# A change to a kernel

A Trainium2 kernel in raw Bass. Each change is traced through the code before it is run; then its result is given, and at the end why.

## The inputs

From the reference program:

~~~python
D_MODEL = 1024
BATCH = 1
SEQ = 512
DEPTH = 2
HEAD_DIM = 64
ROPE_THETA = 10000.0
NORM_EPS = 1e-6
BLOCK = 128
A_HEADS = 6
IDX_HEADS = 8
IDX_DIM = 64
TOPK_MAX = 256
B_GROUPS = ((128, 1), (512, 4), (2048, 16))
B_HEADS_PER_GROUP = 4
B_HEADS = B_HEADS_PER_GROUP * len(B_GROUPS)
C_HEADS = 8
C_KV_HEADS = 2
C_WINDOW = 128
N_BRANCHES = 3
D_FF = 4 * D_MODEL
IN_WIDTHS = (A_HEADS * HEAD_DIM, HEAD_DIM, HEAD_DIM,
             IDX_HEADS * IDX_DIM, IDX_DIM, IDX_HEADS,
             B_HEADS * HEAD_DIM, B_HEADS * HEAD_DIM, B_HEADS * HEAD_DIM,
             C_HEADS * HEAD_DIM, C_KV_HEADS * HEAD_DIM, C_KV_HEADS * HEAD_DIM,
             N_BRANCHES * D_MODEL)
IN_WIDTH = sum(IN_WIDTHS)
CTX_LEN = 256
GRID_W = 64
FOURIER_WIDTH = D_MODEL // 4
N_FOURIER_HEADS = 4
FOURIER_HEAD_DIM = FOURIER_WIDTH // N_FOURIER_HEADS
V_HEAD_DIM = 64
QK_NOPE_DIM = 64
QK_ROPE_DIM = 32
QK_HEAD_DIM = QK_NOPE_DIM + QK_ROPE_DIM
MLA_WIDTH = N_MLA_HEADS * V_HEAD_DIM
N_MOD = 6
def setup_inputs(seed=0):
    out = dict(first_inputs(seed))
    for name, value in second_inputs(seed + 1).items():
        if name != "x":
            out[name + "_2"] = value
    return out
def setup_inputs(seed=0):
    import zlib
    import numpy as np
    out = dict(_drawn_inputs(seed))
    spreads = {}
    factors = {'idx_k_norm': 3.43,
     'sinks': 8.0,
     'ctx_2': 3.958,
     'g_mix_2': 8.0,
     'b_fourier_2': 8.0,
     'g_q_a_2': 8.0,
     'g_kv_a_2': 8.0,
     'g_ffn_2': 6.681,
     'b_dw_2': 6.765,
     'g_final_2': 2.822}
    for name, (base, spread) in spreads.items():
        noise = np.random.default_rng([zlib.crc32(name.encode()), seed]).standard_normal(out[name].shape)
        drawn = base * np.exp(spread * noise) if base else spread * noise
        out[name] = __import__('jax').numpy.asarray(drawn.astype(out[name].dtype))
    for name, factor in factors.items():
        out[name] = (out[name] * factor).astype(out[name].dtype)
    return out
~~~

## The kernel

This version passes the check below. Parts that the changes do not touch are left out, as marked.

~~~python
from contextlib import ExitStack
import numpy as np
import concourse.bass as bass
from concourse import mybir
P = 128
F32 = mybir.dt.float32
F32R = mybir.dt.float32r
I32 = mybir.dt.int32
ACT = mybir.ActivationFunctionType
ALU = mybir.AluOpType
AX = mybir.AxisListType
D = 1024
# ... lines 13 to 15 left out
DEPTH = 2
HD = 64
# ... lines 18 to 36 left out
SL_A, SL_B, SL_BV, SL_C, SL_ADA, SL_MERGE, SL_WO, SL_MLP, SLABS1 = 0, 5, 11, 14, 18, 42, 62, 66, 98
ADA_SLABS = SL_MERGE - SL_ADA
# ... lines 39 to 48 left out
NORMS1 = 2
# ... lines 50 to 55 left out
def shape_constants():
# ... lines 57 to 66 left out
    half = HD // 2
    inv = (np.float32(10000.0) ** (-np.arange(half, dtype=np.float32) / np.float32(half))).astype(np.float32)
    inv = np.tile(inv, 4)[:, None]
    sign = np.where((np.arange(P) // half) % 2 == 0, -1.0, 1.0).astype(np.float32)[:, None]
# ... lines 71 to 84 left out
SLAB_BASE2 = DEPTH * SLABS1
SLABS_ALL = DEPTH * (SLABS1 + SLABS2)
# ... lines 87 to 99 left out
def slab2(l, c, i=0, step=0):
    return slab_of(SLAB_BASE2 + l * SLABS2 + c, 0, 0, i, step)
def pieces(l, both=None):
    lat, con = (0, T, 0), (1, TC, T)
    return (lat, con) if (l == 0 if both is None else both) else (lat,)
def win_steps(l):
# ... lines 106 to 108 left out
    for side, n, c0 in pieces(l, True):
        out.append(("norm", f"mix{l}{side}", KT, n, c0))
        if side == 0:
            out.append(("slab", 0))
        out += [("tile", c, side, n, c0) for c in order[0] if side == 0 or both(c)]
    out += [("split", 0), ("slab", 1)]
    out += [("tile", c, side, n, c0) for side, n, c0 in pieces(l, True) for c in order[1] if side == 0 or both(c)]
    out += [("split", 1)]
    for side, n, c0 in pieces(l):
        out.append(("norm", f"q{l}{side}", 3, n, c0))
        if side == 0:
            out.append(("slab", 2))
        out += [("tile", c, side, n, c0) for c in order[2]]
    out.append(("split", 2))
    for side, n, c0 in pieces(l, True):
        out.append(("norm", f"kv{l}{side}", 1, n, c0))
        if side == 0:
            out.append(("slab", 3))
        out.append(("tile", 6, side, n, c0))
    out.append(("split", 3))
    numbered = []
    for step in out:
# ... lines 131 to 137 left out
def norms2():
    k, n, out = (DEPTH * NORMS1 + 1) * KT, DEPTH * NORMS1 + 1, {}
# ... lines 140 to 196 left out
def two_stacks(nc, io, out):
    m, s = Names(), Names()
    with ExitStack() as ctx:
        at = 16512
        m.hT, at = place(nc, at, "hT", [P, KT, T])
        m.wst, at = place(nc, at, "wst", [P, 2, SLAB])
        m.whi, at = place(nc, at, "whi", [P, 2, SLAB], F32R)
        m.wlo, at = place(nc, at, "wlo", [P, 2, SLAB], F32R)
# ... lines 205 to 330 left out
        s.hi_ready, s.lo_ready = sem("hi_ready"), sem("lo_ready")
# ... lines 332 to 387 left out
        def hold(engine, sem, value):
            engine.wait_ge(sem, value)
            engine.sem_inc(s.held, 1)
        @block.sync
        def _(sp):
            sp.dma_start(m.sm1[:, :], io["small_1"]).then_inc(s.gain_in, 16)
            sp.dma_start(m.wst[:, 0, :], io["weights"][0]).then_inc(s.loaded[0], 16)
            for k in range(0, KT, 2):
                sp.dma_start(m.hT[:, k:k + 2, :], io["x_t"][:, k:k + 2, :]).then_inc(s.h_in[k // 2], 16)
            sp.dma_start(m.wst[:, 1, :], io["weights"][1]).then_inc(s.loaded[1], 16)
# ... lines 398 to 400 left out
            with sp.Fori(1, SLABS_ALL // 2) as i:
                for slot in range(2):
                    sp.wait_ge(s.hi_ready, 2 * i + slot + 1)
                    sp.wait_ge(s.lo_ready, 2 * i + slot + 1)
                    sp.dma_start(m.wst[:, slot, :],
                                 io["weights"][bass.ds(2 * i + slot, 1)].rearrange("a p n -> p (a n)")
                                 ).then_inc(s.loaded[slot], 16)
            sp.wait_ge(s.final_ready, 1)
            sp.dma_start(out, m.hT[:, :, :]).then_inc(s.out_done, 16)
            sp.wait_ge(s.out_done, 16)
        @block.gpsimd
        def _(pool):
            def stage(item, parity, g, tile_ap, row0, qb):
                if g == 0:
                    pool.wait_ge(s.s_done, item + 1)
                return nc.gpsimd.tensor_copy(
                    m.qs[row0:row0 + HD, parity, g, :],
# ... lines 418 to 427 stand in the diff
                        for par in range(2):
                            item = item0 + IT_IDX + (qb - 1) * IDX_HEADS + 2 * i + par
                            stage(item, par, 0, pick(m.IQ, i), par * HD, qb).then_inc(s.q_staged, 1)
                for qb in range(QB):
                    with pool.Fori(0, A_HEADS // 2) as i:
                        for par in range(2):
                            item = item0 + IT_A + qb * A_HEADS + 2 * i + par
                            stage(item, par, 0, pick(m.AQ, i), par * HD, qb).then_inc(s.q_staged, 1)
                for qb in range(QB):
                    with pool.Fori(0, B_HPG // 2) as i:
                        for par in range(2):
                            item = item0 + IT_B + qb * B_HPG + 2 * i + par
                            for g in range(3):
                                last = stage(item, par, g, pick(m.BQK, 2 * g + i), par * HD, qb)
                            last.then_inc(s.q_staged, 1)
                for qb in range(QB):
                    with pool.Fori(0, C_HEADS // 2) as i:
# ... lines 445 to 450 stand in the diff
                    for n, (qb, j, side) in enumerate(items2(l)):
                        item = item_base2(l) + len(items2(l)) * hg + n
                        hold(pool, s.s2_done, item + 1)
                        c = side * T + qb * P
                        nc.gpsimd.tensor_copy(m.qs2[0:QH, n % 2, :], m.Q4[0:QH, j, c:c + P]).then_inc(s.q2_staged, 1)
        @block.tensor
        def _(pe):
            def slab_split(slab):
                pe.wait_ge(s.hi_ready, slab + 3)
                pe.wait_ge(s.lo_ready, slab + 3)
            def columns_tile(bank, slot, kts, col, rh, rl, k0=0, late=()):
                for n, k in enumerate(kts):
                    for k_late, sem_, value in late:
                        if k == k_late:
                            pe.wait_ge(sem_, value)
                    w_hi = m.whi[:, slot, k * 256 + col:k * 256 + col + P]
                    w_lo = m.wlo[:, slot, k * 256 + col:k * 256 + col + P]
# ... lines 468 to 472 left out
            def tokens_tile(bank, slot, block_, col, n):
                for k in range(KT):
                    x_hi = m.xh[:, k, block_ * P:(block_ + 1) * P]
                    x_lo = m.xl[:, k, block_ * P:(block_ + 1) * P]
                    w_hi = m.whi[:, slot, k * 256 + col:k * 256 + col + n]
                    w_lo = m.wlo[:, slot, k * 256 + col:k * 256 + col + n]
# ... lines 479 to 547 left out
            pe.sem_inc(s.sq_used, 2)
            pe.sem_inc(s.s_done, 2)
            pe.sem_inc(s.t_done, 2)
            pe.sem_inc(s.pv_done, 2)
            for l in range(DEPTH):
                slab0, tile0, free0 = l * SLABS1, l * TILES1, l * FREES1
# ... lines 554 to 558 left out
                for sl in range(5):
                    slab_split(slab0 + SL_A + sl)
                    for t in range(1 if sl == 4 else 2):
                        bank_free(v)
                        late = [(k, s.x_ready, l * NORMS1 * KT + k + 1) for k in range(KT)] if v == FR_A else ()
                        done(columns_tile(v % 4, (SL_A + sl) % 2, range(KT), t * P, m.xh, m.xl, late=late))
                        if v == (3 if l == 0 else 0):
                            if l == 0:
                                pe.wait_ge(s.consts_in, 16)
                            norm_sums(l * NORMS1)
# ... lines 569 to 577 left out
                with pe.Fori(0, 3) as i:
                    for sl in range(2):
                        slab_split(slab0 + SL_B + 2 * i + sl)
                        for t in range(2):
                            bank_free(FR_B + 4 * i + 2 * sl + t)
                            done(columns_tile((FR_B + 2 * sl + t) % 4, (SL_B + sl) % 2, range(KT), t * P,
# ... lines 584 to 592 left out
                for sl in range(3):
                    slab_split(slab0 + SL_BV + sl)
                    for b in range(QB):
                        v = FR_BV + 4 * sl + b
                        bank_free(v)
                        done(tokens_tile(v % 4, (SL_BV + sl) % 2, b, 0, 256))
                for sl in range(2):
                    slab_split(slab0 + SL_C + sl)
                    for t in range(2):
                        v = FR_C + 2 * sl + t
                        bank_free(v)
                        done(columns_tile(v % 4, (SL_C + sl) % 2, range(KT), t * P, m.xh, m.xl))
                slab_split(slab0 + SL_C + 2)
                v = FR_C + 4
                bank_free(v)
                done(columns_tile(v % 4, (SL_C + 2) % 2, range(KT), 0, m.xh, m.xl))
                slab_split(slab0 + SL_C + 3)
                v = FR_C + 5
                bank_free(v)
                done(columns_tile(v % 4, (SL_C + 3) % 2, range(KT), 0, m.xh, m.xl))
# ... lines 613 to 629 left out
                def rows_of(i, slot):
                    pe.wait_ge(s.loaded[slot], 16 * ((l * SLABS1 + SL_ADA) // 2 + i + 1))
                    for k in range(KT):
                        last = pe.matmul(ps[5 + slot][0:2, 0:256], m.cs[:, k, :], m.wst[:, slot, k * 256:(k + 1) * 256],
# ... lines 634 to 655 left out
                for n, g in enumerate(groups):
                    def item(i, par, g=g, before=groups[n - 1], after=(groups + [None])[n + 1], n=n):
# ... lines 658 to 661 left out
                        elif after is not None:
# ... lines 663 to 687 left out
                with pe.Fori(0, 2) as jp:
                    for half in range(2):
                        for g in range(3):
                            c = SL_MERGE + 5 * half + g
                            slab_split(slab0 + c + 10 * jp)
                            for t in range(2):
                                u = 6 * half + 2 * g + t
                                pe.wait_ge(s.gate_free, l * 24 + 12 * jp + u + 1)
                                done(columns_tile(4 + u % 4, c % 2, range(KT), t * P, m.xh, m.xl))
                        c = SL_MERGE + 5 * half + 3
                        pe.wait_ge(s.ol_ready, (l + 1) * 9)
                        slab_split(slab0 + c + 10 * jp)
                        for b, (kts, k0) in enumerate((((0, 1, 2), 0), ((3, 4), 0), ((0, 1, 2, 3), 5))):
                            if b == 2:
                                c += 1
                                slab_split(slab0 + c + 10 * jp)
                            for t in range(2):
                                v = FR_MERGE + 6 * half + 2 * b + t
                                bank_free(v + 12 * jp)
                                done(columns_tile(v % 4, c % 2, kts, t * P, m.oh, m.ol, k0))
                hold(pe, s.m_ready, (l + 1) * KT - 2)
                with pe.Fori(0, 2) as i:
                    for sl in range(2):
                        slab_split(slab0 + SL_WO + 2 * i + sl)
                        for t in range(2):
                            v = FR_WO + 2 * sl + t
                            bank_free(v + 4 * i)
                            done(columns_tile(v % 4, (SL_WO + sl) % 2, range(KT), t * P, m.mh, m.ml,
                                              late=[(KT - 2, s.m_ready, (l + 1) * KT)] if t == 0 else ()))
                def up(q, i):
                    for sl in range(2):
                        slab_split(slab0 + SL_MLP + 8 * q + 2 * i + sl)
                        for t in range(2):
                            first = isinstance(q, int) and q == i == sl == t == 0
                            late = [(k, s.x_ready, (l * NORMS1 + 1) * KT + k + 1) for k in range(KT)] if first else ()
                            v = FR_MLP + 2 * sl + t
                            bank_free(v + 16 * q + 4 * i)
                            done(columns_tile(v % 4, (SL_MLP + sl) % 2, range(KT), t * P, m.xh, m.xl, late=late))
                            if first:
                                norm_sums(l * NORMS1 + 1)
                def down(q):
                    with pe.Fori(0, 2) as i:
                        for sl in range(2):
                            pe.wait_ge(s.acc_free, free0 + FR_MLP + 16 * q + 7 + 4)
                            late = [(KT - 1, s.acc_free, free0 + FR_MLP + 16 * q + 8 + 4)]
                            slab_split(slab0 + SL_MLP + 8 * q + 4 + 2 * i + sl)
                            for t in range(2):
                                v = FR_MLP + 8 + 2 * sl + t
                                bank_free(v + 16 * q + 4 * i)
                                done(columns_tile(v % 4, (SL_MLP + sl) % 2, range(KT), t * P, m.uh, m.ul,
# ... lines 738 to 745 left out
            norm_sums(DEPTH * NORMS1)
# ... lines 747 to 751 left out
            def columns2(bank, slot, kts, col, step, rh, rl, n, k0=0, late=()):
                for a, k in enumerate(kts):
# ... lines 754 to 756 left out
                    w_hi = m.whi[:, slot, k * step + col:k * step + col + P]
                    w_lo = m.wlo[:, slot, k * step + col:k * step + col + P]
# ... lines 759 to 777 left out
            pe.sem_inc(s.s2_done, 2)
            pe.sem_inc(s.t2_done, 2)
            pe.sem_inc(s.pv2_done, 2)
            for l in range(DEPTH):
# ... lines 782 to 787 left out
                for step in win_steps(l):
                    if step[0] == "slab":
# ... lines 790 to 801 left out
                with pe.Fori(0, 3) as hg:
# ... lines 803 to 818 left out
                    for blk in range(6):
                        b = bank2(tile, per * hg)
                        o = ps[b][:, 0:HG * VH]
                        wv = [w[:, slot, 0:512].rearrange("p (h d) -> p h d", h=HG)[:, :, VH:2 * VH]
                              for w in (m.whi, m.wlo)]
# ... lines 824 to 955 left out
        def _(act):
            def split(slab, slot, turn, tiles):
                act.wait_ge(s.loaded[slot], 16 * (turn + 1))
                if tiles is not None:
                    act.wait_ge(s.acc_ready, tiles)
                act.activation(m.whi[:, slot, :], m.wst[:, slot, :], ACT.Copy).then_inc(s.hi_ready, 1)
            def swap_halves(rope, tile_count, src, rows=P):
                if tile_count is not None:
# ... lines 964 to 1001 left out
            def mlp_slab(l, c, q, i):
                return l * SLABS1 + c + 8 * q + 2 * i, c % 2, l * (SLABS1 // 2) + c // 2 + 4 * q + i
            act.sem_inc(s.hi_ready, 2)
            act.sem_inc(s.of_ready, 2)
            act.sem_inc(s.t_copied, 2)
            act.sem_inc(s.r_ready, 2)
            act.sem_inc(s.t2_tail, 1)
            act.sem_inc(s.mh_ready, 1)
            split(0, 0, 0, None)
# ... lines 1011 to 1015 left out
            split(1, 1, 0, None)
# ... lines 1017 to 1024 left out
            for l in range(DEPTH):
                tile0, rope0, free0 = l * TILES1, l * ROPES1, l * FREES1
                def next_split(c, tiles, i=0, step=0):
                    split(*slab_of(c + 2, l, SLABS1, i, step), tile0 + tiles)
                norm(l * NORMS1)
                r = RP_A
                for sl, tiles, count in ((0, (0, 1), 2), (1, (2, 3), 4), (2, (4, 5), 6), (3, (6, 7), 8), (4, (), 9)):
# ... lines 1032 to 1034 left out
                    next_split(SL_A + sl, count)
                with act.Fori(0, 3) as i:
                    for sl in range(2):
# ... lines 1038 to 1041 left out
                        next_split(SL_B + sl, TL_B + 2 * sl + 2 + 4 * i, i, 2)
# ... lines 1043 to 1046 left out
                for sl in range(3):
                    next_split(SL_BV + sl, TL_BV + 4 * sl + 4)
                for t in range(4):
                    r = RP_C + t
                    swap_halves((rope0 + r, r % 2), tile0 + TL_C + t + 1, ps[(FR_C + t) % 4])
                    if t % 2:
                        next_split(SL_C + t // 2, TL_C + t + 1)
# ... lines 1054 to 1063 left out
                with act.Fori(0, ADA_SLABS // 2) as i:
                    for slot in range(2):
                        act.wait_ge(s.ada_used, l * ADA_SLABS + 2 * i + slot + 1)
                        act.sem_inc(s.hi_ready, 1)
                        act.sem_inc(s.lo_ready, 1)
                        act.activation(m.rows[0:2, slot, :], ps[5 + slot][0:2, 0:256], ACT.Copy
                                       ).then_inc(s.row_copied, 1)
                for sl in range(2):
                    split(*slab_of(SL_MERGE + sl, l, SLABS1), tile0 + TL_C + 9)
# ... lines 1073 to 1094 left out
                with act.Fori(0, 2) as jp:
                    for half in range(2):
                        t0 = TL_MERGE + 12 * half
                        for g in range(3):
                            for t in range(2):
                                u = 6 * half + 2 * g + t
                                act.wait_ge(s.gate_free, l * 24 + 12 * jp + u + 5)
                                act.activation(m.sg[:, 2 * g + t, :], m.sg[:, 2 * g + t, :], ACT.Sigmoid
                                               ).then_inc(s.sig_ready, 1)
                            next_split(SL_MERGE + 5 * half + g, t0 + 2 * g + 2 + 24 * jp, jp, 10)
                        next_split(SL_MERGE + 5 * half + 3, t0 + 10 + 24 * jp, jp, 10)
                        next_split(SL_MERGE + 5 * half + 4, t0 + 12 + 24 * jp, jp, 10)
                        for t in range(2):
                            act.wait_ge(s.mt_ready, l * 8 + 4 * jp + 2 * half + t + 2)
                            act.activation(m.mh[:, bass.ds(4 * jp + 2 * half + t, 1), :].rearrange("p a n -> p (a n)"),
                                           m.mt[:, t, :], ACT.Copy).then_inc(s.mh_ready, 1)
                for sl in range(4):
# ... lines 1112 to 1115 left out
                    next_split(SL_WO + sl, TL_WO + 2 * sl + 2)
                norm(l * NORMS1 + 1)
                for q in range(4):
                    with act.Fori(0, 2) as i:
                        for sl in range(2):
# ... lines 1121 to 1125 left out
                            split(*mlp_slab(l, SL_MLP + sl + 2, q, i), tile0 + TL_MLP + 2 * sl + 2 + 16 * q + 4 * i)
                    for sl in range(4):
# ... lines 1128 to 1133 left out
                        split(*slab_of(SL_MLP + 8 * q + 4 + sl + 2, l, SLABS1), tiles)
            norm(DEPTH * NORMS1)
# ... lines 1136 to 1139 left out
            def heads2(name, kt, n, dst, shift=None):
                k0 = NORMS2[name][0]
                for k in range(kt):
                    act.wait_ge(s.xn_ready, k0 + k + 1 - X_OFF)
                    src = m.xn2[:, (k0 + k) % 2, 0:n]
                    if shift is None:
# ... lines 1146 to 1151 left out
            act.wait_ge(s.sq_ready, (DEPTH * NORMS1 + 1) * KT)
# ... lines 1153 to 1156 left out
            act.sem_inc(s.exp2_ready, 2)
            act.sem_inc(s.ot2_copied, 2)
            act.sem_inc(s.ab_copied, 2)
            for l in range(DEPTH):
# ... lines 1161 to 1163 left out
                def next2(c, tiles, i=0, step=0):
                    if l == DEPTH - 1 and isinstance(i, int) and c + 2 >= SLABS2:
                        return
                    split(*slab2(l, c + 2, i, step), tiles)
                act.wait_ge(s.mod_ready, l + 1)
                t = tl["win"]
                for step in win_steps(l):
                    if step[0] == "tile":
                        t = step[1] + 1
                    elif step[0] == "split":
# ... lines 1174 to 1288 left out
        def _(dve):
            STT, TT, TS = nc.vector.scalar_tensor_tensor, nc.vector.tensor_tensor, nc.vector.tensor_scalar
            def split(slab, slot):
                dve.wait_ge(s.hi_ready, slab + 3)
                TT(m.wlo[:, slot, :], m.wst[:, slot, :], m.whi[:, slot, :].bitcast(F32), ALU.subtract
                   ).then_inc(s.lo_ready, 1)
            def rotate(rope, src, dests, cos, sin, rows=P, frees=None):
                dve.drain()
                dve.wait_ge(s.swap_ready, rope[0] + 1)
                xs = m.xs[0:rows, rope[1], :]
                ins = TT(m.xc[0:rows, :], src[0:rows, :], cos[0:rows, :], ALU.mult)
                if frees:
                    ins.then_inc(s.acc_free, frees)
                TT(xs, xs, sin[0:rows, :], ALU.mult)
                dve.drain()
                for r0, r1, dst in dests:
                    ins = TT(dst, m.xc[r0:r1, :], m.xs[r0:r1, rope[1], :], ALU.add)
                ins.then_inc(s.rope_done, 1)
            def col(buf, i):
                return buf[:, bass.ds(i, 1), :].rearrange("p a n -> p (a n)")
            def squares(h):
                dve.drain()
# ... lines 1311 to 1320 stand in the diff
                nc.vector.reciprocal(m.rstd[:, :], m.rstd[:, :])
                dve.drain()
            def tail(n, k, gain):
                dve.wait_ge(s.xh_ready, n * KT + k + 1)
                STT(m.xl[:, k, :], m.hT[:, k, :], m.sm1[:, gain + k:gain + k + 1], m.xh[:, k, :].bitcast(F32),
                    ALU.mult, ALU.subtract).then_inc(s.x_ready, 1)
            def attention(item0, soft0, pairs, segs, width, parts, normalize_before, sink=None):
                def item(i, par):
                    n = soft0 + 2 * i + par
                    dve.wait_ge(s.t_done, n + 1)
                    least = -TAKEN
                    nmax = m.nmax[:, par:par + 1]
                    hold(dve, s.s_done, item0 + 2 * i + par + 3)
                    if sink is not None:
                        least = m.S[:, par, width - 1:width]
                        nc.vector.tensor_copy(least, sink(par, i))
# ... lines 1337 to 1345 left out
                    if parts:
                        dve.sem_inc(s.max_ready, 1)
                    else:
                        ins.then_inc(s.max_ready, 1)
                        dve.drain()
                    dve.sem_inc(s.s_free, 1)
                for par in range(2):
                    item(0, par)
                normalize_before()
                with dve.Fori(1, pairs) as i:
                    for par in range(2):
                        item(i, par)
            def normalize(group, soft_end, heads, dst):
                dve.wait_ge(s.pv_done, soft_end + 2)
                nc.vector.reciprocal(m.rden[:, 0:heads], m.den[:, group % 2, 0:heads])
                dve.drain()
                TT(dst.rearrange("p (h d) -> p h d", d=HD),
# ... lines 1363 to 1369 stand in the diff
            dve.sem_inc(s.s_free, 2)
            dve.sem_inc(s.part_free, 3)
            dve.sem_inc(s.r_used, 2)
            dve.sem_inc(s.mt_ready, 1)
            dve.sem_inc(s.t2_copied, 1)
# ... lines 1375 to 1387 stand in the diff
            c2 = float(np.float32(np.round((TWO_PI - c1) * 2 ** 19) / 2 ** 19))
            c3 = float(np.float32(TWO_PI - c1 - c2))
            nc.vector.tensor_copy(m.ang[:, :], m.posi[:, :])
            dve.drain()
            TS(m.ang[:, :], m.ang[:, :], inv, None, ALU.mult)
            for which, dst in ((0, m.red), (1, m.ang)):
                dve.drain()
                TS(m.turns[:, :], m.ang[:, :], 1.0 / TWO_PI, 0.25 if which == 0 else 0.0, ALU.mult, ALU.add)
                dve.drain()
                TS(m.turns[:, :], m.turns[:, :], ROUND, -ROUND, ALU.add, ALU.add)
                dve.drain()
                STT(dst[:, :], m.turns[:, :], -c1, m.ang[:, :], ALU.mult, ALU.add)
                dve.drain()
                STT(dst[:, :], m.turns[:, :], -c2, dst[:, :], ALU.mult, ALU.add)
                dve.drain()
# ... lines 1403 to 1406 left out
                    dve.drain()
                TS(dst[:, :], dst[:, :], 3.1415925, -3.1415925, ALU.min, ALU.max).then_inc(s.angles, 1)
            TS(m.nsink[:, :], m.sm1[:, 42:58], -1.0, None, ALU.mult)
            dve.wait_ge(s.h_squared, KT)
            half = KT // 2
            while half > 1:
                TT(m.BQK[:, 0:half, :], m.BQK[:, 0:half, :], m.BQK[:, half:2 * half, :], ALU.add)
                dve.drain()
                half //= 2
            TT(m.sq[:, 1, :], m.BQK[:, 0, :], m.BQK[:, 1, :], ALU.add)
            dve.wait_ge(s.tables, 2)
            TS(m.sinT[:, :], m.sinT[:, :], sign, None, ALU.mult)
            dve.drain()
            for l in range(DEPTH):
                slab0, tile0, rope0 = l * SLABS1, l * TILES1, l * ROPES1
# ... lines 1422 to 1429 stand in the diff
                for sl in range(5):
                    if sl < 4:
                        for t in range(2):
                            tile = r
                            src = ps[(FR_A + tile) % 4]
                            if tile < 3:
                                dst = whole(m.AQ[:, tile, :])
                            elif tile == 3:
                                dst = [(0, HD, m.AK[0:HD, :]), (0, HD, m.AK[HD:P, :])]
                            else:
                                dst = whole(m.IQ[:, tile - 4, :])
                            if tile == 3:
                                dve.wait_ge(s.swap_ready, rope0 + r + 1)
                                TT(m.vT[HD:P, 0, :], src[HD:P, :], m.rstd[HD:P, :], ALU.mult)
                            rotate((rope0 + r, r % 2), src, dst, m.cosR, m.sinR, frees=1)
                            r += 1
                    if sl == 4:
                        dve.wait_ge(s.acc_ready, tile0 + 9)
                        TT(m.vT[HD:P, 1, :], ps[(FR_A + 8) % 4][HD:P, :], m.rstd[HD:P, :], ALU.mult
                           ).then_inc(s.vt_ready, 1)
                        TT(m.ikraw[0:HD, :], ps[(FR_A + 8) % 4][0:HD, :], m.rstd[0:HD, :], ALU.mult
                           ).then_inc(s.acc_free, 1)
                        dve.drain()
                        TT(m.iknorm[0:HD, :], m.ikraw[0:HD, :], m.ikraw[0:HD, :], ALU.mult).then_inc(s.ik_sq, 1)
                        dve.wait_ge(s.acc_ready, tile0 + 17)
                        turned = ps[(FR_A + 9) % 4][:, :].rearrange("p (j b d) -> p j b d", j=2, b=QB)
# ... lines 1456 to 1469 stand in the diff
                nc.vector.reciprocal(m.rik[0:HD, :], m.rik[0:HD, :])
                dve.drain()
                STT(m.iknorm[0:HD, :], m.ikraw[0:HD, :], m.sm1[0:HD, 40 + l:41 + l], m.rik[0:HD, :],
                    ALU.mult, ALU.mult).then_inc(s.ik_norm, 1)
                rotate((rope0 + RP_IK, RP_IK % 2), m.iknorm, [(0, HD, m.IK[0:HD, :]), (0, HD, m.IK[HD:P, :])],
                       m.cosT, m.sinT, HD)
                dve.wait_ge(s.rtok_done, l + 1)
                nc.vector.tensor_copy(m.rtok[:, :], ps[5][:, 0:QB])
                dve.drain()
                for sl in range(3):
                    for b in range(QB):
                        t = 4 * sl + b
# ... lines 1482 to 1493 stand in the diff
                dve.wait_ge(s.vt_ready, 2 * l + 2)
                dve.sem_inc(s.acc_free, 1)
                dve.wait_ge(s.acc_ready, tile0 + TL_C + 9)
                nc.vector.tensor_copy(m.VC[:, :, :].rearrange("p b n -> p (b n)"), ps[(FR_C + 6) % 4][:, :]
                                      ).then_inc(s.acc_free, 3)
                offs = {1: 0, 2: 256, 3: 640}
                dve.wait_ge(s.masks_in, 16)
                for qb in range(1, QB):
                    n = (qb + 1) * P
                    acc = m.MA[:, offs[qb]:offs[qb] + n]
                    nc.vector.tensor_copy(acc, m.masks[:, M_CAUSAL + 512 - n:M_CAUSAL + 512])
                    with dve.Fori(0, IDX_HEADS // 2) as i:
                        for par in range(2):
                            dve.drain()
                            dve.wait_ge(s.r_ready, l * IT_A + IT_IDX + (qb - 1) * IDX_HEADS + 2 * i + par + 3)
                            STT(acc, m.R[:, par, 0:n], m.IW[:, qb, bass.ds(2 * i + par, 1)], acc,
                                ALU.mult, ALU.add).then_inc(s.r_used, 1)
                for qb in range(1, QB):
                    n = (qb + 1) * P
                    acc = m.MA[:, offs[qb]:offs[qb] + n]
                    dve.drain()
                    with dve.Fori(0, TOPK // 8) as _i:
                        nc.vector.max(m.top8[:, :], acc)
                        dve.drain()
                        nc.vector.match_replace(acc, m.top8[:, :], acc, TAKEN)
                        dve.drain()
                    TS(acc, acc, 0.5 * TAKEN, NEG, ALU.is_gt, ALU.mult)
# ... lines 1521 to 1528 stand in the diff
                        n = (qb + 1) * P
                        near = P if qb == 0 else 2 * P
                        mk = lambda base, size, w: m.masks[:, base + size - w:base + size]
                        it0, sx0, heads, dst = ((IT_A, SX_A, A_HEADS, m.OA), (IT_B, SX_B, B_HPG, m.OB),
                                                (IT_C, SX_C, C_HEADS, m.OC))[branch]
                        sink, width = None, n
                        if branch == 0:
                            mask = mk(M_CAUSAL, 512, n) if qb == 0 else m.MA[:, offs[qb]:offs[qb] + n]
                            segs = lambda par: [(par, 0, n, mask)]
                        elif branch == 1:
                            width = near + 2 * n
                            segs = lambda par: [(0, 0, near, mk(M_B0, 256, near)), (1, near, n, mk(M_B1, 512, n)),
                                                (2, near + n, n, mk(M_B2, 512, n))]
                        else:
                            width = near + 1
                            segs = lambda par: [(par, 0, near, mk(M_C, 256, near))]
                            sink = lambda par, i: m.nsink[:, bass.ds(l * 8 + 4 * par + i, 1)]
                        before = (lambda args=last_group: normalize(*args)) if last_group else (lambda: None)
                        soft0 = l * SOFTS1 + sx0 + qb * heads
                        attention(l * ITEMS1 + it0 + qb * heads, soft0, heads // 2, segs, width, branch == 1, before,
                                  sink)
                        last_group = (branch * QB + qb, soft0 + heads, heads, dst[:, qb, :])
                normalize(*last_group)
                for j in range(9):
                    dve.wait_ge(s.oh_ready, l * 9 + j + 1)
                    TT(m.ol[:, j, :], m.of[:, j % 2, :], m.oh[:, j, :].bitcast(F32), ALU.subtract
                       ).then_inc(s.ol_ready, 1)
                with dve.Fori(0, 2) as jp:
                    for half in range(2):
                        for g in range(3):
                            for t in range(2):
                                u = 6 * half + 2 * g + t
# ... lines 1561 to 1567 stand in the diff
                                dve.drain()
                                dve.wait_ge(s.acc_ready, tile0 + TL_MERGE + 12 * half + 6 + 2 * b + t + 1 + 24 * jp)
                                if b == 0 and t == 0:
                                    dve.wait_ge(s.sig_ready, l * 24 + 12 * jp + 6 * half + 6)
                                if b == 0:
                                    dve.wait_ge(s.mh_ready, l * 8 + 4 * jp + 2 * half + 1)
                                    TT(m.mt[:, t, :], ps[v % 4][:, :], m.sg[:, t, :], ALU.mult).then_inc(s.acc_free, 1)
                                    continue
                                TT(m.mtmp[:, :], ps[v % 4][:, :], m.sg[:, 2 * b + t, :], ALU.mult
                                   ).then_inc(s.acc_free, 1)
                                dve.drain()
# ... lines 1579 to 1587 stand in the diff
                            TT(col(m.ml, k), m.mt[:, t, :], col(m.mh, k).bitcast(F32), ALU.subtract
                               ).then_inc(s.m_ready, 1)
                dve.drain()
                nc.vector.memset(m.sq[:, 1, :], 0.0)
                for sl in range(4):
                    for t in range(2):
                        j = 2 * sl + t
                        dve.wait_ge(s.acc_ready, tile0 + TL_WO + j + 1)
# ... lines 1596 to 1605 stand in the diff
                            for t in range(2):
                                n = l * 32 + 8 * q + 4 * i + 2 * sl + t
                                dve.wait_ge(s.acc_ready, tile0 + TL_MLP + 16 * q + 4 * i + 2 * sl + t + 1)
                                STT(m.ur[:, t, :], ps[(FR_MLP + 2 * sl + t) % 4][:, :], 0.0, m.rstd[:, :],
                                    ALU.max, ALU.mult).then_inc(s.relu_ready, 1)
                                dve.drain()
                                TT(m.us[:, t, :], m.ur[:, t, :], m.ur[:, t, :], ALU.mult)
                                dve.drain()
                                dve.wait_ge(s.uh_ready, n + 1)
# ... lines 1615 to 1621 stand in the diff
                    for sl in range(4):
                        for t in range(2):
                            j = 2 * sl + t
                            dve.wait_ge(s.acc_ready, tile0 + TL_MLP + 8 + 16 * q + j + 1)
                            h = m.hT[:, j, :]
                            TT(h, h, ps[(FR_MLP + j) % 4][:, :], ALU.add).then_inc(s.acc_free, 1)
                            if q == 3:
# ... lines 1629 to 1635 stand in the diff
            for k in range(KT):
                STT(m.hT[:, k, :], m.hT[:, k, :], m.sm1[:, 32 + k:33 + k], m.rstd[:, :], ALU.mult, ALU.mult)
            dve.drain()
            def norm2(name, kt, n, src, gain, shift=None, dst=None, width=D):
                k0, n0 = NORMS2[name]
                if summed(name):
                    dve.drain()
                    dve.sem_inc(s.sq_ready, kt)
                while later:
                    split(*later.pop())
                for k in range(0 if summed(name) else kt):
                    dve.wait_ge(s.sq_used, k0 + k + 1)
                    h = src(k)
                    TT(m.sq2[:, (k0 + k) % 2, 0:n], h, h, ALU.mult).then_inc(s.sq_ready, 1)
                dve.wait_ge(s.sq_used, k0 + kt + 2)
# ... lines 1651 to 1657 left out
                for k in range(kt):
                    if dst is None:
# ... lines 1660 to 1662 left out
                        normed(0)
                    if k + 1 < kt:
                        if k:
                            dve.wait_ge(s.x_ready, k0 + k - X_OFF)
                        normed(k + 1)
                    head, tail = dst
                    xn = m.xn2[:, (k0 + k) % 2, 0:n]
                    dve.wait_ge(s.xh_ready, k0 + k + 1 - X_OFF)
                    if shift is None:
                        last = TT(tail(k), xn, head(k).bitcast(F32), ALU.subtract)
                    else:
                        last = STT(tail(k), xn, shift(k), head(k).bitcast(F32), ALU.add, ALU.subtract)
                    last.then_inc(s.x_ready, 1)
                return last
            def x_pair(side):
# ... lines 1678 to 1683 stand in the diff
                tl = tiles2(l)
                lat_con = pieces(l)
                ns = len(lat_con)
                def next2(c, i=0, step=0):
                    if l == DEPTH - 1 and isinstance(i, int) and c + 2 >= SLABS2:
                        return
                    number, slot, _ = slab2(l, c + 2, i, step)
                    if c in (S2_FOUR + 5, SLABS2 - 1):
                        later.append((number, slot))
                    else:
                        split(number, slot)
                def ready(tile):
                    dve.wait_ge(s.acc_ready, tile + 1)
                mod = m.mod[:, :, :, :].rearrange("p a k s -> p (a k s)")
                TT(mod, m.mods[:, l, :], m.sm2[:, C2["b_ada"] + 96 * l:C2["b_ada"] + 96 * (l + 1)], ALU.add)
# ... lines 1699 to 1711 left out
                for step in win_steps(l):
                    if step[0] == "split":
# ... lines 1714 to 1730 left out
                    elif step[0] == "tile":
# ... lines 1732 to 1744 left out
                        else:
                            nc.vector.tensor_copy(m.krr[64:96, 0, T:TA], bank[64:96, 0:n]).then_inc(s.acc_free, 1)
                            dve.drain()
                            dve.sem_inc(s.kr_ready, 1)
# ... lines 1749 to 1812 left out
                for j in range(6):
                    for side, w, _ in lat_con:
                        head, tail = x_pair(side)
                        dve.wait_ge(s.oth_ready, at_ + 1)
                        TT(tail(2 + j), m.ot2[:, n % 2, 0:w], head(2 + j).bitcast(F32), ALU.subtract
# ... lines 1818 to 1821 left out
                for side, w, c0 in lat_con:
                    for c in range(2):
                        dve.wait_ge(s.f2h_ready, f + 1)
                        TT(m.f2l[:, c, c0:c0 + w], m.f2[:, c, 0:w], m.f2h[:, c, c0:c0 + w].bitcast(F32), ALU.subtract
# ... lines 1826 to 1828 left out
                for c in range(2):
                    bf = m.sm2[:, C2["b_f"] + 2 * l + c:C2["b_f"] + 2 * l + c + 1]
                    for side, n, _ in lat_con:
                        head, tail = x_pair(side)
                        dve.wait_ge(s.oth_ready, at_ + 1)
                        STT(tail(c), ps[t % 4][:, 0:n], bf, head(c).bitcast(F32), ALU.add, ALU.subtract
# ... lines 1835 to 1839 left out
                dve.sem_inc(s.mixed, 2 * ns)
# ... lines 1841 to 1863 left out
                for c, (pair0, pairs, first) in enumerate(FFN_CHUNKS):
                    with dve.Fori(0, pairs // 2) as i:
                        for sl in range(2):
                            for side, n, c0 in lat_con:
# ... lines 1868 to 1885 left out
                                TT(m.gl[:, bass.ds(u, 1), c0:c0 + n].rearrange("p a n -> p (a n)"), m.gu[:, 0:n],
                                   m.gh[:, bass.ds(u, 1), c0:c0 + n].rearrange("p a n -> p (a n)").bitcast(F32),
                                   ALU.subtract).then_inc(s.gl_ready, 1)
# ... lines 1889 to 1997 left out
~~~

## The check

Each version is built for the chip and then run in the instruction-level simulator with its race detector on. The run must end, and the outputs must be finite and agree with the reference within bounds. A version can fail by a data race, a semaphore race, a deadlock, NaN or inf, wrong values, a read of memory that it has not written, or a refusal by the build. The simulator fills memory that was never written with NaN and refuses most reads of bytes that still belong to an earlier tile.

## Change 1, to the kernel above

~~~diff
--- before.py
+++ after.py
@@ -418,10 +418,18 @@
                     tile_ap[row0:row0 + HD, qb * P:(qb + 1) * P])
             def pick(buf, i):
                 return buf[:, bass.ds(i, 1), :].rearrange("p a n -> p (a n)")
+            def split(slab, slot):
+                pool.wait_ge(s.hi_ready, slab + 3)
+                nc.gpsimd.tensor_tensor(m.wlo[:, slot, :], m.wst[:, slot, :], m.whi[:, slot, :].bitcast(F32),
+                                        ALU.subtract).then_inc(s.lo_ready, 1)
+            pool.sem_inc(s.lo_ready, 2)
             nc.gpsimd.memset(m.qs[:, :, :, :], 0.0)
             pool.drain()
             for l in range(DEPTH):
                 item0 = l * ITEMS1
+                for c in range(SL_ADA):
+                    split(l * SLABS1 + c, c % 2)
+                pool.drain()
                 hold(pool, s.rope_done, l * ROPES1 + ROPES1 + 2)
                 for qb in range(1, QB):
                     with pool.Fori(0, IDX_HEADS // 2) as i:
@@ -445,6 +453,12 @@
                         for par in range(2):
                             item = item0 + IT_C + qb * C_HEADS + 2 * i + par
                             stage(item, par, 0, pick(m.CQ, i), par * HD, qb).then_inc(s.q_staged, 1)
+                pool.drain()
+                for c in range(SL_MERGE, SLABS1):
+                    split(l * SLABS1 + c, c % 2)
+            for c in range(2):
+                split(SLAB_BASE2 + c, c % 2)
+            pool.drain()
             for l in range(DEPTH):
                 with pool.Fori(0, 3) as hg:
                     hold(pool, s.acc_free, tiles2(l)["hg"] - FREE_OFF + (24 if l == 0 else 20) * (hg + 1) + 4)
@@ -1311,10 +1325,8 @@
                 TT(m.sq[:, 0, :], h, h, ALU.mult)
                 dve.drain()
                 TT(m.sq[:, 1, :], m.sq[:, 1, :], m.sq[:, 0, :], ALU.add)
-            def stats(n, split_between=None):
+            def stats(n):
                 dve.sem_inc(s.sq_ready, KT)
-                if split_between is not None:
-                    split(*split_between)
                 dve.wait_ge(s.sq_used, (n + 1) * KT + 2)
                 TS(m.rstd[:, :], ps[4][:, :], 1.0 / D, EPS, ALU.mult, ALU.add).then_inc(s.var_ready, 1)
                 dve.wait_ge(s.std_ready, n + 1)
@@ -1363,7 +1375,6 @@
                    ps[6 + group % 2][:, 0:heads * HD].rearrange("p (h d) -> p h d", d=HD),
                    m.rden[:, 0:heads].unsqueeze(2).broadcast_to([P, heads, HD]), ALU.mult).then_inc(s.o_ready, 1)
                 dve.drain()
-            dve.sem_inc(s.lo_ready, 2)
             dve.sem_inc(s.acc_free, 4)
             dve.sem_inc(s.rope_done, 2)
             dve.sem_inc(s.o_ready, 2)
@@ -1375,13 +1386,11 @@
             dve.sem_inc(s.gu_ready, 1)
             dve.sem_inc(s.gate_free, 4)
             dve.sem_inc(s.xn_ready, DEPTH * NORMS1 * KT)
-            split(0, 0)
             dve.wait_ge(s.gain_in, 16)
             for k in range(KT):
                 if k % 2 == 0:
                     dve.wait_ge(s.h_in[k // 2], 16)
                 tail(0, k, 0)
-            split(1, 1)
             dve.wait_ge(s.pos_in, 16)
             dve.wait_ge(s.consts_in, 16)
             c1 = 6.28125
@@ -1422,8 +1431,6 @@
                 stats(l * NORMS1)
                 TT(m.cosR[:, :], m.cosT[:, :], m.rstd[:, :], ALU.mult)
                 TT(m.sinR[:, :], m.sinT[:, :], m.rstd[:, :], ALU.mult).then_inc(s.rstd_ready, 1)
-                def next_split(c, i=0, step=0):
-                    split(slab0 + c + 2 + i * step, c % 2)
                 def whole(ap):
                     return [(0, P, ap)]
                 r = RP_A
@@ -1456,14 +1463,12 @@
                         nc.vector.tensor_copy(m.VA[:, :, :], turned[:, 0, :, :])
                         TS(m.IW[:, :, :], turned[:, 1, :, 0:IDX_HEADS], float(np.float32(IDX_HEADS ** -0.5)), None,
                            ALU.mult).then_inc(s.acc_free, 8)
-                    next_split(SL_A + sl)
                 with dve.Fori(0, 3) as i:
                     for sl in range(2):
                         for t in range(2):
                             j = 2 * sl + t
                             rotate((rope0 + RP_B + 4 * i + j, (RP_B + j) % 2), ps[(FR_B + j) % 4],
                                    whole(col(m.BQK, 4 * i + j)), m.cosR, m.sinR, frees=1)
-                        next_split(SL_B + sl, i, 2)
                 dve.wait_ge(s.ik_stat, l + 1)
                 TS(m.rik[0:HD, :], ps[4][0:HD, :], 1.0 / HD, EPS, ALU.mult, ALU.add).then_inc(s.ik_var, 1)
                 dve.wait_ge(s.ik_std, l + 1)
@@ -1482,12 +1487,9 @@
                         dve.wait_ge(s.acc_ready, tile0 + TL_BV + t + 1)
                         TS(m.VB[:, b, sl * 256:(sl + 1) * 256], ps[(FR_BV + t) % 4][:, 0:256], m.rtok[:, b:b + 1], None,
                            ALU.mult).then_inc(s.acc_free, 1)
-                    next_split(SL_BV + sl)
                 for t in range(4):
                     r = RP_C + t
                     rotate((rope0 + r, r % 2), ps[(FR_C + t) % 4], whole(m.CQ[:, t, :]), m.cosR, m.sinR, frees=1)
-                    if t % 2:
-                        next_split(SL_C + t // 2)
                 rotate((rope0 + RP_C + 4, (RP_C + 4) % 2), ps[(FR_C + 4) % 4], whole(m.CK[:, :]), m.cosR, m.sinR, frees=1)
                 dve.wait_ge(s.acc_ready, tile0 + TL_C + 6)
                 TT(m.vT[:, 0, :], ps[(FR_C + 5) % 4][:, :], m.rstd[:, :], ALU.mult).then_inc(s.vt_ready, 1)
@@ -1521,8 +1523,6 @@
                 hold(dve, s.ada_turned, (l + 1) * ADA_SLABS)
                 nc.vector.tensor_copy(m.mods[:, bass.ds(l, 1), :].rearrange("p a n -> p (a n)"),
                                       ps[7][:, 0:6 * KT * 2])
-                for sl in range(2):
-                    split(slab0 + SL_MERGE + sl, sl)
                 last_group = None
                 for branch in range(3):
                     for qb in range(QB):
@@ -1561,7 +1561,6 @@
                                 dve.wait_ge(s.acc_ready, tile0 + TL_MERGE + 12 * half + 2 * g + t + 1 + 24 * jp)
                                 TT(m.sg[:, 2 * g + t, :], ps[4 + u % 4][:, :], m.rstd[:, :], ALU.mult
                                    ).then_inc(s.gate_free, 1)
-                            next_split(SL_MERGE + 5 * half + g, jp, 10)
                         for b in range(3):
                             for t in range(2):
                                 v = FR_MERGE + 6 * half + 2 * b + t
@@ -1579,9 +1578,6 @@
                                 ins = TT(m.mt[:, t, :], m.mt[:, t, :], m.mtmp[:, :], ALU.add)
                                 if b == 2:
                                     ins.then_inc(s.mt_ready, 1)
-                            if b == 1:
-                                next_split(SL_MERGE + 5 * half + 3, jp, 10)
-                        next_split(SL_MERGE + 5 * half + 4, jp, 10)
                         for t in range(2):
                             k = 4 * jp + 2 * half + t
                             dve.wait_ge(s.mh_ready, l * 8 + k + 2)
@@ -1596,10 +1592,8 @@
                         TT(m.hT[:, j, :], m.hT[:, j, :], ps[(FR_WO + j) % 4][:, :], ALU.add).then_inc(s.acc_free, 1)
                         squares(m.hT[:, j, :])
                         tail(l * NORMS1 + 1, j, 16 + 8 * l)
-                    if sl < 3:
-                        next_split(SL_WO + sl)
-                dve.drain()
-                stats(l * NORMS1 + 1, (slab0 + SL_WO + 3 + 2, (SL_WO + 3) % 2))
+                dve.drain()
+                stats(l * NORMS1 + 1)
                 for q in range(4):
                     with dve.Fori(0, 2) as i:
                         for sl in range(2):
@@ -1615,7 +1609,6 @@
                                 k = 4 * i + 2 * sl + t
                                 TT(col(m.ul, k), m.us[:, t, :], col(m.uh, k).bitcast(F32), ALU.subtract
                                    ).then_inc(s.acc_free, 1)
-                            next_split(SL_MLP + sl, 8 * q + 2 * i, 1)
                     if q == 3:
                         dve.drain()
                         nc.vector.memset(m.sq[:, 1, :], 0.0)
@@ -1629,7 +1622,6 @@
                                 squares(h)
                             if q == 3 and l + 1 < DEPTH:
                                 tail((l + 1) * NORMS1, j, 8 * (l + 1))
-                        next_split(SL_MLP + 8 * q + 4 + sl)
                 dve.drain()
                 dve.sem_inc(s.acc_free, 2)
             stats(DEPTH * NORMS1)
@@ -1678,6 +1670,7 @@
                 a, b = (m.xch, m.xcl) if side else (m.xh, m.xl)
                 return (lambda k: a[:, k, :]), (lambda k: b[:, k, :])
             dve.sem_inc(s.o2_ready, 2)
+            dve.wait_ge(s.lo_ready, SLAB_BASE2 + 4)
             dve.wait_ge(s.sm2_in, 16)
             later = []
             for l in range(DEPTH):
~~~

### Trace

1. Hunks in order.
   - Pool gains `split`, `pool.sem_inc(s.lo_ready, 2)`, a loop over `range(SL_ADA)` plus a drain before `hold(pool, s.rope_done, ...)`. It touches wst, whi, wlo, hi_ready and lo_ready.
   - Pool gains splits of c = 42..97 after the branch C staging, then `SLAB_BASE2 + 0, 1`.
   - `stats` loses `split_between`.
   - DVE loses `sem_inc(s.lo_ready, 2)`, `split(0, 0)` and `split(1, 1)`.
   - DVE loses `next_split` and its calls in A, B, BV, C, merge, WO and MLP, and the two splits before attention.
   - DVE gains `dve.wait_ge(s.lo_ready, SLAB_BASE2 + 4)` before the second stack.

2. Is every slab split exactly once, in the order of the hi splits? ACT does 0 and 1. `next_split(SL_A + sl)` gives 2..6, B gives 7..12, BV gives 13, 14, 15, and C at t = 1, 3 gives 16, 17. That is 18 slabs, and `range(SL_ADA)` is 0..17. ADA slabs 18..41 have no split; ACT adds 1 to each semaphore for each of them. Then come 42, 43, merge 44..63, WO 64..67, MLP 68..99. For l = 0 Pool does 42..97 and then l = 1 starts at 98, 99. For l = 1 ACT ends with 196 and 197, which are the `SLAB_BASE2 + c` pair. Slots are c % 2, and l*98 is even, so slab parity equals the slot. The sets agree.

3. Counts. Pool starts lo_ready at 2; slab 0 makes it 3. PE's `slab_split(0)` waits for 3, and sync for slab 2 (i = 1, slot 0) waits for 3. Slab 17 gives 20, ADA brings 44, slab 42 gives 45 = 42 + 3. Slab 97 gives 100, slab 98 gives 101, and slab 197 gives 200. The new DVE wait is 196 + 4 = 200, exactly the value after slab 197.

4. Can Pool overwrite wlo while PE still reads it? For slab n + 2, Pool waits `hi_ready >= slab + 3`. ACT raised that only after `act.wait_ge(s.acc_ready, tiles)`, with tiles covering slab n; for example slab 2 waits for tile0 + 2. For slab 42 ACT waits tile0 + TL_C + 9, past every tile of slabs 16 and 17. The chain PE, ACT, Pool closes it. Slabs 0 and 1 have no earlier reader.

5. Can ACT overwrite whi, or sync wst, while Pool reads them? Sync waits `s.lo_ready` at n + 1, the count after slab n - 2, and that increment rides on the Pool instruction. By the Trainium skill's GPSIMD reference, such an instruction completes only when all eight cores have drained. ACT writes whi for n + 2 after PE's tiles of slab n, and PE passed `pe.wait_ge(s.lo_ready, slab + 3)` first. Both close.

6. lo_ready has three incrementing engines. Could ACT's ADA increment stand in for Pool's slab 17? ACT adds after `s.ada_used`. PE runs `slab_split(slab0 + SL_C + 3)`, waiting for 20, before `rows_of` is defined and called, so 17 is counted before any ADA matmul. In the other direction, Pool's slab 42 waits for hi_ready 45, which ACT raises after its ADA loop in program order. For l = 1 the same holds with 98 added. Between Pool and DVE, the first second-stack split on DVE stands after the wait for 200, when Pool has no lo increment left. Without that wait the late Pool increments could mix with DVE's; the line closes this.

7. Deadlock: Pool now serves two jobs in one stream. Before the index staging it must finish slab 17. Its next wait was for `l * ROPES1 + ROPES1 + 2` ropes, all of the layer, including C tiles, the last of which DVE rotated only after its `next_split` of slab 17. Therefore nothing staged was available earlier, and no engine needs staging to reach slab 17. ACT's path to hi of 17 needs rope swaps and PE tiles, and these need DVE frees; DVE no longer waits on hi_ready there. PE at slab 16 needs lo of 16, which Pool gives once hi arrives. This is acyclic.

8. During attention Pool stages all items, and slab 42 waits behind them. Does attention need slab 42 or 44? ACT splits 42 and 43 into whi before attention. Their loads need lo_ready 43 and 44, which ACT's ADA increments supply (2 + 18 + 24 = 44). Sync then blocks for slab 44 on lo_ready 45 until staging ends. The printed sync stream carries nothing but weights in that loop. The last staged item needs s_done from PE, and PE's attention needs no slab; `slab_split(slab0 + c + 10 * jp)` stands after it. Through merge, WO and MLP Pool has only splits. At l = 1 the order repeats. This closes too.

9. End of the first stack: DVE reaches the wait for 200 after `stats(DEPTH * NORMS1)`. That needs `std_ready` from ACT's final `norm`, which follows ACT's split of 197. Pool only waits for hi_ready 200, already raised. Loads of 196 and 197 need lo_ready 197 and 198, the counts after 194 and 195. Pool's own second-stack hold on acc_free comes after its last split, so it cannot block it.

10. Did a removed DVE instruction hide a read-after-write? The skill's vector page states that the DRAIN does not make same-engine reads safe without an intervening op or a semaphore, so each gap is tested.
   - A, B, C: `rotate` opens with `dve.drain()`.
   - BV: rtok is copied, then drained; the VB writes go to distinct slices.
   - Merge: mt with `mt_ready` is read after `dve.wait_ge(s.mh_ready, l * 8 + k + 2)`. mh_ready starts at 1, so for k = 0 value 2 means ACT has read mt[0] after mt_ready 2; for k = 1 value 3 follows mt_ready 3. The mt write is ordered through ACT.
   - WO and q == 3: `squares` opens with a drain, and another stands before `stats`.
   - MLP up: ur is written, drained, read; us is drained before ul. The next trip writes ur of another t, or of the same t after `uh_ready` n + 1.
   - MLP down: consecutive j touch different hT slices; across q there are drains in the up loop.
   - Before attention: the mods copy is followed by other buffers; the MA masks of qb = 1 come after the drains of qb = 0.

11. Did the removed hi_ready waits order DVE against another engine's access? sg at half 1: DVE waited `sig_ready` for all six of the previous half. In the layer loop, writes to xl at `tail` follow acc_ready of a WO or down tile, behind all PE reads of xl, because matmuls complete in program order. None was carried by hi_ready.

12. Operand legality: Pool's subtract takes three [128, SLAB] SBUF tiles, none in PSUM, which GPSIMD may not touch. It computes in fp32, input whi is bitcast to F32, and the output keeps the F32R tile that DVE wrote before. Values match the former ones. Pool sharing the port with DVE only delays. Neighbours on Pool: `memset` of qs and the staging copies touch other buffers than wlo, and drains separate them. wst, whi and wlo are written by sync, ACT and Pool before PE's first read at lo_ready 3.

13. Weighing: the riskiest new access is Pool's write of wlo during slab turnover, closed by `pool.wait_ge(s.hi_ready, slab + 3)` with ACT's acc_ready wait. The riskiest count is the handover of lo_ready to DVE, closed by the wait for 200. No fault follows from the printed lines; the remaining doubt lies in unprinted lines. The forecast is a pass.

Verdict before the run: it passes the check (chance of passing: 84 in 100).

### Result

The version passed the check. It also gave the right result on a Trainium2 chip.

## Why change 1 passed

A near version failed with a semaphore race:

~~~text
SemaphoreRace: DVE (I-23420) increments semaphore 108:lo_ready from 200 to 201 and is not ordered after SP (I-25936)'s wait for it >= 200, which can be met by Pool (I-1709) (incremented it to 200) and also by this update: on hardware the wait may pass after either.
~~~

From that version to this one:

~~~diff
--- before.py
+++ after.py
@@ -1671,4 +1671,5 @@
                 return (lambda k: a[:, k, :]), (lambda k: b[:, k, :])
             dve.sem_inc(s.o2_ready, 2)
+            dve.wait_ge(s.lo_ready, SLAB_BASE2 + 4)
             dve.wait_ge(s.sm2_in, 16)
             later = []
~~~

The riskiest place is the handover of `lo_ready` from Pool to DVE. Slab n brings the count to n + 3, so Pool's `split(SLAB_BASE2 + c, c % 2)` for slab 197 makes it 200. DVE's first second-stack split, slab 198, makes it 201.

Without the added wait, that split waits only for `hi_ready` 201. ACT's split of slab 198 needs its load, and SP issues the load at `lo_ready >= 199`. PE's slab 196 also needs only 199. Nothing in that chain covers Pool's step to 200. DVE could increment first, and SP's wait for 200, before loading slab 199, could pass while Pool was still reading `m.wst` slot 1 for slab 197.

The near version's message names this: Pool (I-1709) or DVE (I-23420) can satisfy SP (I-25936)'s wait. `dve.wait_ge(s.lo_ready, SLAB_BASE2 + 4)` holds DVE until 200 is reached, so only Pool can supply it. The message states the deciding rule: a wait must not be satisfiable by an alternative, unordered increment. Before the change, DVE issued both increments in one stream.

The earlier handovers hold: PE's `slab_split(slab0 + SL_C + 3)` precedes the ADA matmuls that gate ACT's increments, and Pool's slab 42 waits for `hi_ready` 45, after ACT's ADA loop. This version was also correct on the chip.

The trace in hindsight. The forecast was right. Step 6 decided it: "Without that wait the late Pool increments could mix with DVE's", closed by the wait for 200, a value step 3 counted correctly. It did not name the wait that the message reports, SP's for 200. The result settles the doubts about slot turnover and deadlock for this version. Step 9 leans on the left-out body of `norm`, and step 13 leaves a remainder to unprinted lines; the pass settles that for this run.

To carry over. When increments of one counting semaphore move to another engine, check at every handover that the new engine's first increment is ordered after the old engine's last, or after each wait that it could otherwise help to meet. A wait on the data-ready chain may cover only the count before it, as 199 did here.
